# A change to a kernel

A Trainium2 kernel in raw Bass. Each change is traced through the code before it is run; then its result is given, and at the end why.

## The inputs

From the reference program:

~~~python
D_MODEL = 2048
BATCH = 1
SEQ = 256
DEPTH = 1
MEM_LEN = 256
MLA_HEADS = 8
MLA_NOPE_DIM = 128
MLA_ROPE_DIM = 64
MLA_QK_DIM = MLA_NOPE_DIM + MLA_ROPE_DIM
MLA_V_DIM = 128
MLA_Q_RANK = 512
MLA_KV_RANK = 256
SB_HEADS = 8
SB_HEAD_DIM = 128
MLA_OUT = MLA_HEADS * MLA_V_DIM
SB_OUT = SB_HEADS * SB_HEAD_DIM
D_MIX = MLA_OUT + SB_OUT
IN_SPLITS = (MLA_Q_RANK,
             MLA_Q_RANK + MLA_KV_RANK,
             MLA_Q_RANK + MLA_KV_RANK + MLA_ROPE_DIM,
             MLA_Q_RANK + MLA_KV_RANK + MLA_ROPE_DIM + SB_OUT,
             MLA_Q_RANK + MLA_KV_RANK + MLA_ROPE_DIM + 2 * SB_OUT)
IN_COLS = MLA_Q_RANK + MLA_KV_RANK + MLA_ROPE_DIM + 3 * SB_OUT
MEM_HEADS = 4
MEM_HEAD_DIM = 128
N_GROUPS = 4
EXPERTS_PER_GROUP = 8
N_EXPERTS = N_GROUPS * EXPERTS_PER_GROUP
TOP_K = 2
D_EXPERT = 512
Q_BLOCK = 128
ROPE_THETA = 10000.0
EPS = 1e-6
kernel_name = "hymba_mla_stickbreaking_hiermoe_block"
~~~

The reference program's inputs, by name, type and shape:

~~~text
x: float32 [1, 256, 2048]
mem: float32 [1, 256, 2048]
positions: int32 [1, 256]
norm_mix: float32 [1, 2048]
w_in: float32 [1, 2048, 3904]
norm_q_lat: float32 [1, 512]
w_q_b: float32 [1, 512, 1536]
norm_kv_lat: float32 [1, 256]
w_kv_b: float32 [1, 256, 2048]
norm_mla_out: float32 [1, 1024]
norm_sb_out: float32 [1, 1024]
w_out: float32 [1, 2048, 2048]
norm_mem_x: float32 [1, 2048]
norm_mem_src: float32 [1, 2048]
w_mem_q: float32 [1, 2048, 512]
w_mem_kv: float32 [1, 2048, 1024]
w_mem_o: float32 [1, 512, 2048]
norm_ffn: float32 [1, 2048]
w_group: float32 [1, 2048, 4]
b_group: float32 [1, 4]
w_expert_router: float32 [1, 2048, 32]
b_expert: float32 [1, 32]
w_gate: float32 [1, 32, 2048, 512]
w_up: float32 [1, 32, 2048, 512]
w_down: float32 [1, 32, 512, 2048]
norm_final: float32 [2048]
~~~

## The kernel

This version passes the check below. Parts that the changes do not touch are left out, as marked.

~~~python
from contextlib import ExitStack
import concourse.bass as bass
from concourse import mybir
F32 = mybir.dt.float32
F32R = mybir.dt.float32r
I32 = mybir.dt.int32
U32 = mybir.dt.uint32
ALU = mybir.AluOpType
ACT = mybir.ActivationFunctionType
AX = mybir.AxisListType.X
P = 128
SEQ, D = 256, 2048
TT = SEQ // P
KD = D // P
Q_RANK, KV_RANK, ROPE = 512, 256, 64
HEADS, HD = 8, 128
MEM_HEADS = 4
GROUPS, PER_GROUP = 4, 8
EXPERTS = GROUPS * PER_GROUP
FE = 512
# ... lines 21 to 26 stand in the diff
SC_MLA = float(HD + ROPE) ** -0.5
SC_SB = float(HD) ** -0.5
BLK = 3 * P
RING = 4
BY_GAIN = 3
X_PARTS = 4
MIX_TURNS = [(2,), (3, 4), (5,), (6,), (7,), (), (), ()]
UK = 2
UN = 512
Q_LAT, KV_LAT, SB_Q, SB_K, SB_V, Q_PE, Q_NOPE, K_NOPE, V_MLA = 0, 1, 2, 4, 6, 8, 9, 11, 13
MEM_K, MEM_V, W_OUT, MEM_Q, MEM_O, CHUNKS = 15, 16, 17, 25, 26, 30
def chunk_tiles(c):
# ... lines 39 to 44 left out
    return MEM_HEADS if c >= MEM_O else KD
def chunk_cols(c):
    return KV_RANK + ROPE if c == KV_LAT else UN
UNITS = []
# ... lines 49 to 68 left out
SPLIT_K = dict(SPLITS)
SPLIT_BANK = []
# ... lines 71 to 76 left out
def layer(nc, x, mem, positions, norm_mix, w_in, norm_q_lat, w_q_b, norm_kv_lat, w_kv_b,
# ... lines 78 to 82 left out
    def S(name):
        if name not in sems:
            sems[name] = ctx.enter_context(nc.semaphore(name))
        return sems[name]
    with ctx:
        base = nc.sbuf_base + (-nc.sbuf_base) % 64
        at = [base]
        limit = nc.sbuf_usable_end
        def place(name, shape, dt=F32, offset=None):
            size = 4
            for s in shape[1:]:
                size *= s
            if offset is None:
                offset = at[0]
                at[0] += size + (-size) % 64
            assert offset + size <= limit, (name, offset + size, limit)
            return nc.alloc_sbuf_tensor_at(name, shape, dt, offset=offset)
        x_res = place("x_res", [P, TT, D])
        a_hi_at = at[0]
        a_hi = place("a_hi", [P, KD, SEQ], F32R)
        a_lo_at = at[0]
        a_lo = place("a_lo", [P, KD, SEQ], F32R)
        w_at = at[0]
        w_raw = place("w_raw", [P, RING, UK, UN])
        w_hi = place("w_hi", [P, RING, UK, UN], F32R)
        w_lo = place("w_lo", [P, RING, UK, UN], F32R)
        nat = place("nat", [P, 2, TT, UN])
        km_t = place("km_t", [P, MEM_HEADS, SEQ])
        v_mem = place("v_mem", [P, TT, UN])
        ident = place("ident", [P, P])
# ... lines 113 to 118 stand in the diff
        before = sb_mask[:, 0:P]
        g_nat_at = at[0]
        g_nat = place("g_nat", [86, P])
        g_t = place("g_t", [P, 86])
        g_ffn = place("g_ffn", [P, KD])
        sums = place("sums", [P, 16])
# ... lines 125 to 130 stand in the diff
        rel = place("rel", [P, 2, TT])
        chunk_ss = place("chunk_ss", [P, TT, 4])
        head_ss = place("head_ss", [P, TT, 2, HEADS])
        head_junk = place("head_junk", [P, HD])
        n_iter = place("n_iter", [P, 4], I32)
        pos_i = place("pos_i", [P, TT], I32)
        e_at = at[0]
# ... lines 138 to 142 left out
        k_at = at[0]
# ... lines 144 to 146 left out
        o_at = at[0]
# ... lines 148 to 152 left out
        cq_lo = place("cq_lo", [P, 4, SEQ], F32R, offset=k_at + 4096)
        ckv_hi = place("ckv_hi", [P, 2, SEQ], F32R, offset=at[0])
        ckv_lo = place("ckv_lo", [P, 2, SEQ], F32R, offset=at[0] + 2048)
        gu = [place("gu0", [P, 2, 2, KD // 2, FE], offset=e_at),
              place("gu1", [P, 2, 2, KD // 2, FE], offset=w_at)]
        down0 = place("down0", [P, 2, D], offset=e_at + 4 * 16 * 1024)
        down1 = place("down1", [P, 2, D], offset=a_lo_at)
        a2_hi = place("a2_hi", [P, KD, SEQ], F32R, offset=e_at)
        a2_lo = place("a2_lo", [P, KD, SEQ], F32R, offset=e_at + 16 * 1024)
        at[0] -= (Q_RANK + KV_RANK + ROPE) * TT * 4
        p_mla = place("p_mla", [P, 2, BLK])
        pt_mla = place("pt_mla", [P, BLK])
        sb_e = place("sb_e", [P, BLK])
        sb_l = place("sb_l", [P, BLK])
        sb_b = place("sb_b", [P, 2, BLK])
        sb_m = place("sb_m", [P, BLK])
        sb_a = place("sb_a", [P, BLK])
# ... lines 170 to 176 left out
        o_mem = place("o_mem", [P, TT, UN], offset=w_at + 48 * 1024)
        memo_lo = place("memo_lo", [P, MEM_HEADS, SEQ], F32R, offset=w_at + 52 * 1024)
        h_t = place("h_t", [P, 2, 4, SEQ], offset=a_hi_at + 4096)
        junk1 = place("junk1", [P, UN], offset=e_at + 40 * 1024)
        junk2 = place("junk2", [P, UN], offset=a_hi_at + 12 * 1024)
        end_at = e_at + 80 * 1024
        w_r = place("w_r", [P, KD, 36], offset=end_at)
        b_r = place("b_r", [P, 36], offset=end_at + 2304)
        rt = place("rt", [P, 800], offset=end_at + 2496)
# ... lines 186 to 191 stand in the diff
        hot_f = place("hot_f", [P, 2, TT, SLOTS], offset=above_at)
        turned_6 = place("turned_6", [P, TT + 1, P], offset=mla_mask_at)
        comb = place("comb", [P, TT, NJ, SLOTS], offset=end_at + 6144)
        sg = place("sg", [P, P], offset=end_at + 6144 + 1024)
        act = place("act", [P, P], offset=end_at + 6144 + 1536)
        g_fin = place("g_fin", [P, D], offset=e_at)
        squares = place("squares", [P, UN], offset=w_at)
        squares_v = place("squares_v", [P, UN], offset=w_at + 2048)
        x_gain = place("x_gain", [P, BY_GAIN, UN], offset=w_at + 4096)
        comb_t, act_t = turned_6[:, 0:TT, :], turned_6[:, TT, :]
        h_nat = place("h_nat", [P, TT, KD, P], offset=a_hi_at)
        ps = [ctx.enter_context(nc.psum_tensor(f"ps{i}", [P, 512], F32)) for i in range(8)]
        def unit_src(c, i):
            rows = slice(i * UK * P, (i + 1) * UK * P)
            def cols(w, n0, n=UN):
                return w[0, rows, n0:n0 + n].rearrange("(k p) n -> p k n", p=P)
            def headed(w, width, h0, nh, lo, hi):
                return w[0, rows, h0 * width:(h0 + nh) * width].rearrange(
                    "(k p) (h c) -> p k h c", p=P, c=width)[:, :, :, lo:hi]
            if MEM_K <= c <= MEM_V:
                return [cols(w_mem_kv, (c - MEM_K) * UN)]
# ... lines 213 to 223 left out
            if c < MEM_Q:
                q, g = divmod(c - W_OUT, 2)
                rows = slice((g * HEADS + i * UK) * P, (g * HEADS + (i + 1) * UK) * P)
# ... lines 227 to 266 left out
        SS_MEM, SS_X, SS_Q, SS_KV, SS_A, SS_B, SS_X1, SS_X2, = range(0, 16, 2)
        block = ctx.enter_context(nc.Block())
        @block.sync
        def _(sp):
            def load_small():
                for gain, r0, rows in ((norm_mem_src, 16, 16), (norm_mem_x, 32, 16),
                                       (norm_q_lat, 48, 4), (norm_kv_lat, 52, 2), (norm_mla_out, 54, 8),
                                       (norm_sb_out, 62, 8), (norm_ffn, 70, 16)):
                    sp.dma_start(g_nat[r0:r0 + rows, :], gain[0].rearrange("(k p) -> k p", p=P)
                                 ).then_inc(S("gains_loaded"), 16)
                for t in range(TT):
                    sp.dma_start(pos_i[:, t:t + 1], positions[0, t * P:(t + 1) * P].rearrange(
                        "(p a) -> p a", a=1)).then_inc(S("pos_loaded"), 16)
                sp.dma_start(g_ffn[:, :], norm_ffn[0].rearrange("(p k) -> p k", k=KD)).then_inc(
                    S("ffn_gain_loaded"), 16)
            for u, (c, i) in enumerate(UNITS):
                if u < X_PARTS:
                    cols = slice(u * D // X_PARTS, (u + 1) * D // X_PARTS)
                    sp.dma_start(x_res[:, :, cols], x[0, :, cols].rearrange("(t p) d -> p t d", p=P)
# ... lines 286 to 288 left out
                if u >= RING:
                    sp.wait_ge(S("w_split"), u - RING + 1)
                dst = w_raw[:, u % RING, :, 0:chunk_cols(c)]
                (src,) = unit_src(c, i)
                if len(src.shape) == 4:
                    for k in range(UK):
                        sp.dma_start(dst[:, k, :].rearrange("p (h c) -> p h c", h=src.shape[2]),
# ... lines 296 to 309 stand in the diff
            def load_down(e, used=None):
                wd = w_down[0, e].rearrange("(j p) d -> p j d", p=P)
                for b, dst in enumerate((down0, down1)):
                    if used is not None:
                        sp.wait_ge(S(f"down_used{b}"), used)
                    for jj in range(2):
                        sp.dma_start(dst[:, jj, :], wd[:, 2 * b + jj, :]).then_inc(
                            S(f"down_loaded{2 * b + jj}"), 16)
            sp.wait_ge(S("w_used"), START[MEM_O])
# ... lines 319 to 330 stand in the diff
            load_down(AHEAD, AHEAD)
            with sp.Fori(0, (EXPERTS - AHEAD - 1) // 2) as i:
                for m in range(2):
                    e = 2 * i + AHEAD + 1 + m
                    load_gate_up(e, (AHEAD + 1 + m) % 2, 2 * i + AHEAD + m)
                    load_down(e, 2 * i + AHEAD + 1 + m)
            sp.wait_ge(S("routed"), 1)
            total = sp.value_load(n_iter[0:1, 0:1], min_val=EXPERTS, max_val=MAX_PASSES * EXPERTS)
            with sp.If(total > EXPERTS):
                with sp.Fori(EXPERTS - 1, total - 1, EXPERTS) as before_:
                    with sp.Fori(0, EXPERTS // 2) as i:
                        for side in range(2):
                            load_gate_up(2 * i + side, side, before_ + 2 * i + side)
                            load_down(2 * i + side, before_ + 2 * i + 1 + side)
            total_1 = sp.value_load(n_iter[0:1, 1:2], min_val=EXPERTS - 1,
                                    max_val=MAX_PASSES * EXPERTS - 1)
            sp.wait_ge(S("gu_used1"), total_1)
            sp.dma_start(g_fin[:, :], norm_final.rearrange("(a d) -> a d", a=1).to_broadcast([P, D])
                         ).then_inc(S("final_gain_loaded"), 16)
            for made, need, t, f in (("final", 2, 0, 0), ("final", NJ, 0, 1), ("final_scaled", 2, 1, 0)):
                sp.wait_ge(S(made), need)
                cols = slice(f * D // 2, (f + 1) * D // 2)
                sp.dma_start(out[0, t * P:(t + 1) * P, cols], x_res[:, t, cols]).then_inc(
                    S("stored"), 16)
            sp.wait_ge(S("final"), NJ + 1)
            sp.wait_ge(S("final_scaled"), BY_GAIN)
            cols = slice(D // 2, D)
            sp.dma_start(out[0, P:2 * P, cols], x_res[:, 1, cols]).then_inc(S("stored"), 16)
            sp.wait_ge(S("stored"), 16 * 2 * TT)
        @block.tensor
        def _(pe):
            def split_turn(name, src, k_from=0, k_to=None):
                k0, kn = SPLIT0[name], SPLIT_K[name]
                for kk in range(k_from // 2, (kn if k_to is None else k_to) // 2):
# ... lines 365 to 369 left out
                    for i in range(2):
                        for t in range(TT):
                            k = 2 * kk + i
                            mm = pe.transpose(ps[SPLIT_BANK[b]][:, i * SEQ + t * P:i * SEQ + (t + 1) * P],
                                              src[:, t, k * P:(k + 1) * P], ident[:, :])
                    mm.then_inc(S("split_turned"), 1)
            def out_turn(n):
# ... lines 377 to 380 left out
                for i in range(2):
                    for t in range(TT):
                        k = 2 * p + i
                        mm = pe.transpose(ps[SPLIT_BANK[b]][:, i * SEQ + t * P:i * SEQ + (t + 1) * P],
                                          o_cat[:, t, k * P:(k + 1) * P], ident[:, :])
                mm.then_inc(S("split_turned"), 1)
            def project_units(c, units, a0=0, hi=a_hi, lo=a_lo):
                kn, n = chunk_tiles(c), chunk_cols(c)
                acc = [ps[acc_bank(c) + t] for t in range(TT)]
                for i in units:
# ... lines 391 to 394 left out
                    pe.wait_ge(S("w_split"), u + 1)
                    for j in range(UK):
                        k = i * UK + j
                        for t in range(TT):
# ... lines 399 to 403 left out
                            mm = pe.matmul(acc[t][:, 0:n], xl, wh, start=False, stop=(k == kn - 1))
                    mm.then_inc(S("w_used"), 1)
            def project(c, a0=0, hi=a_hi, lo=a_lo):
                project_units(c, range(chunk_tiles(c) // UK), a0, hi, lo)
            def turn(c):
# ... lines 409 to 413 left out
                for b in range(1 if c == KV_LAT else 2):
# ... lines 415 to 418 left out
                    for i in range(1 if c == KV_LAT else 2):
                        for t in range(TT):
                            f = 2 * b + i
                            mm = pe.transpose(bank[:, i * SEQ + t * P:i * SEQ + (t + 1) * P],
                                              nat[:, j % 2, t, f * P:(f + 1) * P], ident[:, :])
                    mm.then_inc(S("turned"), 1)
# ... lines 425 to 470 left out
            def scores(h):
# ... lines 472 to 478 left out
                for t in range(TT):
# ... lines 480 to 483 left out
                    mm = pe.matmul(o, qpe_t[po:po + ROPE, h // 2, q], kpe_t[po:po + ROPE, 0:n],
                                   start=False, stop=True)
                mm.then_inc(S("mla_scored"), 1)
# ... lines 487 to 493 left out
            def turn_probs(h):
# ... lines 495 to 497 left out
                for i in range(3):
                    mm = pe.transpose(ps[4][:, i * P:(i + 1) * P], p_mla[:, h % 2, i * P:(i + 1) * P],
                                      ident[:, :])
                mm.then_inc(S("probs_turned"), 1)
# ... lines 502 to 510 left out
            def values(h):
# ... lines 512 to 515 left out
                for m, (ready, w, v) in enumerate((("probs_copied", pt_mla, v_mla),
# ... lines 517 to 522 left out
                    mm = pe.matmul(o[:, (2 * m + 1) * P:(2 * m + 2) * P], w[:, SEQ:BLK],
                                   v[:, 1, d], start=False, stop=True)
                mm.then_inc(S("o_made"), 1)
# ... lines 526 to 529 left out
            pe.wait_ge(S("split_lo"), SPLIT0["mem"] + KD)
# ... lines 531 to 566 left out
            pe.wait_ge(S("split_lo"), SPLIT0["memx"] + KD - 4)
# ... lines 568 to 571 left out
            pe.wait_ge(S("split_lo"), SPLIT0["memx"] + KD)
# ... lines 573 to 576 left out
            def mem_scores(h):
                for t in range(TT):
                    mm = pe.matmul(ps[h][:, t * SEQ:(t + 1) * SEQ], qm_t[:, h, t * P:(t + 1) * P],
                                   km_t[:, h, :], start=True, stop=True)
                mm.then_inc(S("mem_scores"), 1)
            def mem_turn(h):
# ... lines 583 to 585 left out
                for m in range(2):
                    for t in range(TT):
                        mm = pe.transpose(ps[4 + 3 * (h % 2)][:, m * SEQ + t * P:m * SEQ + (t + 1) * P],
                                          pm[:, h % 2, t, m * P:(m + 1) * P], ident[:, :])
                mm.then_inc(S("mem_pturned"), 1)
            def mem_values(h):
                pe.wait_ge(S("mem_pt"), h + 1)
                for t in range(TT):
                    for m in range(2):
                        mm = pe.matmul(ps[5 + t][:, h * HD:(h + 1) * HD],
                                       pmt[:, h % 2, m, t * P:(t + 1) * P],
                                       v_mem[:, m, h * HD:(h + 1) * HD], start=(m == 0), stop=(m == 1))
                mm.then_inc(S("mem_o"), 1)
# ... lines 599 to 609 left out
            def router_turn(q):
                pe.wait_ge(*chunk_out(MEM_O + q))
                for b in range(2):
                    if q >= 1:
                        pe.wait_ge(S("h_copied"), 4 * q - 2 + 2 * b)
                    for i in range(2):
                        for t in range(TT):
                            k = 4 * q + 2 * b + i
                            mm = pe.transpose(ps[4 + b][:, i * SEQ + t * P:i * SEQ + (t + 1) * P],
                                              x_res[:, t, k * P:(k + 1) * P], ident[:, :])
                    mm.then_inc(S("h_turned"), 1)
            def router_logits(q):
                pe.wait_ge(S("h_copied"), 4 * q + 4)
                for i in range(4):
                    k = 4 * q + i
                    for t in range(TT):
                        mm = pe.matmul(ps[6 + t][:, 0:36], h_t[:, q % 2, i, t * P:(t + 1) * P],
                                       w_r[:, k, :], start=(k == 0), stop=(k == KD - 1))
                mm.then_inc(S("logits"), 1)
# ... lines 629 to 639 left out
            pe.wait_ge(S("chosen"), 1)
            sel = rt[:, 528:528 + TT * EXPERTS]
            pe.wait_ge(*chunk_out(CHUNKS - 1))
            pe.matmul(ps[2][:, 0:TT * EXPERTS], before, sel, start=True, stop=False)
            pe.matmul(ps[2][:, EXPERTS:TT * EXPERTS], ones[:, :], sel[:, 0:EXPERTS], start=False,
                      stop=True).then_inc(S("ranked"), 1)
            pe.matmul(ps[3][:, 0:EXPERTS], ones[:, :], sel[:, 0:EXPERTS], start=True, stop=False)
# ... lines 647 to 673 stand in the diff
                        mm = pe.matmul(
                            ps[5][j * SLOTS:(j + 1) * SLOTS, 0:2 * P].rearrange(
# ... lines 676 to 681 stand in the diff
                return pe.matmul(ps[g][:, :], turned_6[rows, t, :], y_sb[rows, :], start=True, stop=True)
            def expert(n, side, loads, m=None):
                for b in range(2):
                    if m is not None:
                        if b == 0:
                            pe.wait_ge(S("y_copied"), n)
                        else:
                            pe.wait_ge(S("y_added"), TT * m + 1)
                        for g in range(NJ):
                            mm = combine(b, g)
                        mm.then_inc(S("combined"), 1)
                    if b == 0:
# ... lines 694 to 700 stand in the diff
                pe.wait_ge(S("act_ready"), n + 1)
                if m is not None:
                    pe.wait_ge(S("bank6_copied"), n)
                for t in range(TT):
                    mm = pe.transpose(ps[6][:, t * P:(t + 1) * P],
# ... lines 706 to 709 left out
                if m is not None:
                    pe.wait_ge(S("y_copied"), n)
                project_down(n)
                if m is not None:
                    pe.wait_ge(S("y_added"), TT * m + TT)
            def project_down(n):
                for b, w in enumerate((down0, down1)):
                    for jj in range(2):
                        j = 2 * b + jj
                        pe.wait_ge(S(f"down_loaded{j}"), 16 * (n + 1))
                        for g in range(NJ):
                            mm = pe.matmul(ps[7][g * SLOTS:(g + 1) * SLOTS, :],
                                           act_t[:, j * SLOTS:(j + 1) * SLOTS],
                                           w[:, jj, g * UN:(g + 1) * UN],
                                           start=(j == 0), stop=(j == NJ - 1))
                    mm.then_inc(S(f"down_used{b}"), 1)
            def last_expert(n, loads, m):
# ... lines 727 to 729 left out
                for b in range(2):
                    pe.wait_ge(*((S("y_copied"), n) if b == 0 else (S("y_added"), TT * m + 1)))
                    for g in range(NJ):
                        mm = combine(b, g)
                    mm.then_inc(S("combined"), 1)
# ... lines 735 to 743 left out
                for t in range(TT):
                    mm = pe.transpose(ps[6][:, t * P:(t + 1) * P],
# ... lines 746 to 753 left out
                for g in range(NJ):
                    rows = slice(g * SLOTS, (g + 1) * SLOTS)
                    pe.matmul(ps[g][:, :], turned_6[rows, 0, :], y_sb[rows, :], start=False,
                              stop=True).then_inc(S("last_combined"), 1)
                for g in range(NJ):
                    rows = slice(g * SLOTS, (g + 1) * SLOTS)
# ... lines 760 to 766 stand in the diff
            expert(0, 0, 1)
            with pe.Fori(0, pairs) as i:
                expert(2 * i + 1, 1, i + 1, 2 * i)
                expert(2 * i + 2, 0, i + 2, 2 * i + 1)
            last_expert(2 * pairs + 1, pairs + 1, 2 * pairs)
        @block.scalar
        def _(sc):
            done = [0]
            def rounded(upto):
                for u in range(done[0], min(upto, len(UNITS))):
                    c, i = UNITS[u]
                    n = chunk_cols(c)
                    per = sum(16 * (UK if len(unit_src(*UNITS[v])[0].shape) == 4 else 1)
# ... lines 780 to 783 left out
                    sc.activation(w_hi[:, u % RING, :, 0:n], w_raw[:, u % RING, :, 0:n],
                                  ACT.Copy).then_inc(S("w_rounded"), 1)
# ... lines 786 to 794 left out
            def split_head(name, g0, used=0, a0=0, hi=a_hi, k_from=0, k_to=None):
                k0, kn = SPLIT0[name], SPLIT_K[name]
                if used:
                    sc.wait_ge(S("w_used"), used)
# ... lines 799 to 836 left out
            sc.activation(g_t[:, 0:16], ps[2][:, 0:16], ACT.Copy).then_inc(S("gains_copied"), 1)
# ... lines 838 to 842 left out
            sc.activation(g_t[:, 16:86], ps[3][:, 16:86], ACT.Copy).then_inc(S("gains_copied"), 1)
# ... lines 844 to 851 left out
            sc.wait_ge(S("rstd"), 1)
# ... lines 853 to 878 left out
            sc.wait_ge(S("rstd"), 3)
# ... lines 880 to 904 left out
            sc.wait_ge(S("rstd"), 4)
            for i in range(HEADS + 1):
                rounded(START[MEM_K] + 2 * i + RING)
                if i >= 1:
# ... lines 909 to 912 left out
                    sc.activation(pt_mla[:, :], ps[4][:, 0:BLK], ACT.Copy).then_inc(
# ... lines 914 to 961 left out
            sc.wait_ge(S("rstd"), 6)
            to_nat(MEM_Q, SS_X1)
            sc.wait_ge(S("w_used"), START[MEM_O])
            for i in range(MEM_HEADS + 1):
# ... lines 966 to 975 left out
                if i >= 1:
# ... lines 977 to 980 left out
                    sc.activation(pmt[:, h % 2].rearrange("p m t -> p (m t)"),
                                  ps[4 + 3 * (h % 2)][:, :],
                                  ACT.Copy).then_inc(S("mem_pt"), 1)
# ... lines 984 to 993 left out
            for i in (2, 3):
                sc.activation(h_t[:, 1, i, :], ps[5][:, i % 2 * SEQ:(i % 2 + 1) * SEQ], ACT.Copy,
                              scale=g_t[:, 82 + i:83 + i]).then_inc(S("h_copied"), 1)
            sc.wait_ge(S("rstd"), 7)
            sc.wait_ge(S("w_used"), len(UNITS))
            sc.wait_ge(S("logits"), 4)
            for t in range(TT):
                sc.activation(h_nat[:, t], x_res[:, t, :].rearrange("q (p k) -> q k p", k=KD), ACT.Copy,
                              scale=rstd[:, SS_X2 + t:SS_X2 + t + 1]).then_inc(S(f"h_ready{t}"), 1)
            sc.wait_ge(S("logits_ready"), 1)
            sc.activation(rt[:, 664:672], rt[:, 656:664], ACT.Exp).then_inc(S("group_exp"), 1)
            sc.wait_ge(S("second_gap"), 1)
            sc.activation(rt[:, 674:676], rt[:, 672:674], ACT.Exp).then_inc(S("second_exp"), 1)
            def slots_copy(n, first=False):
# ... lines 1008 to 1014 stand in the diff
                    sc.wait_ge(S("act_ready"), n)
                sc.activation(sg[:, :], ps[5][:, 0:P], ACT.Silu).then_inc(S("silu"), 1)
                slots_copy(n + 1)
                sc.wait_ge(S("bank6_turned"), n + 1)
                if m is not None:
                    sc.wait_ge(S("combined"), TT * m + TT)
                    sc.wait_ge(S("down_used1"), n)
                sc.activation(turned_6[:, :, :], ps[6][:, 0:(TT + 1) * P].rearrange(
                    "p (t a) -> p t a", t=TT + 1), ACT.Copy).then_inc(S("bank6_copied"), 1)
                sc.wait_ge(S("down_used1"), n + 1)
                sc.activation(y_sb[:, :], ps[7][:, :], ACT.Copy).then_inc(S("y_copied"), 1)
            slots_copy(0, first=True)
# ... lines 1027 to 1040 left out
            sc.activation(turned_6[:, :, :], ps[6][:, 0:(TT + 1) * P].rearrange(
                "p (t a) -> p t a", t=TT + 1), ACT.Copy).then_inc(S("bank6_copied"), 1)
            sc.wait_ge(S("down_used1"), last + 1)
            sc.activation(y_sb[:, :], ps[7][:, :], ACT.Copy).then_inc(S("y_copied"), 1)
# ... lines 1045 to 1057 left out
            for g in range(BY_GAIN):
                sc.wait_ge(S("gain_applied"), g + 1)
                sc.activation(x_res[:, 1, g * UN:(g + 1) * UN], x_gain[:, g, :], ACT.Copy,
                              scale=rstd[:, 1:2]).then_inc(S("final_scaled"), 1)
        @block.vector
        def _(ve):
            done = [0]
            steps = [0]
            def link(ins):
                steps[0] += 1
                ins.then_inc(S("vector_step"), 1)
                ve.wait_ge(S("vector_step"), steps[0])
# ... lines 1070 to 1077 left out
            def split_rest(name, g0, a0=0, hi=a_hi, lo=a_lo, k_from=0, k_to=None):
                k0, kn = SPLIT0[name], SPLIT_K[name]
                for k in range(k_from, kn if k_to is None else k_to):
                    b, i = (k0 + k) // 2, k % 2
                    ve.wait_ge(S("split_hi"), k0 + k - i + 2)
# ... lines 1083 to 1096 left out
            def copy_turned(c):
                dst = None if c == KV_LAT else turned_dst(c)
# ... lines 1099 to 1193 left out
            for i in range(HEADS + 1):
                split_w(START[MEM_K] + 2 * i + RING)
                if i >= 1:
                    h = i - 1
                    ve.wait_ge(S("sb_later"), h + 1)
                    ve.tensor_tensor(sb_b[:, h % 2], ps[5][:, 0:BLK], sb_b[:, h % 2],
                                     ALU.add).then_inc(S("sb_summed"), 1)
                if i < HEADS:
# ... lines 1202 to 1205 left out
                    ve.scalar_tensor_tensor(out=p_mla[:, h % 2], in0=ps[0][:, 0:BLK], scalar=SC_MLA,
                                            in1=mla_mask[:, :], op0=ALU.mult, op1=ALU.add).then_inc(
# ... lines 1208 to 1222 left out
                    ve.scalar_tensor_tensor(out=sb_m[:, :], in0=ps[1][:, 0:BLK],
                                            scalar=-SC_SB, in1=sb_b[:, h % 2], op0=ALU.mult,
                                            op1=ALU.add).then_inc(S("sb_logs"), 1)
# ... lines 1226 to 1276 left out
            def x_sums(col, squares_):
                ve.wait_ge(S("x_squared"), squares_)
                ve.tensor_reduce(sums[:, col:col + TT].rearrange("p (t a) -> p t a", a=1),
                                 chunk_ss[:, :, :], AX, ALU.add).then_inc(S("sums_made"), 1)
            def memx_rests(q):
                split_rest("memx", 32, hi=a2_hi, lo=a2_lo, k_from=4 * q, k_to=4 * q + 4)
            ve.wait_ge(S("rstd"), 5)
# ... lines 1284 to 1325 left out
            def field(a, *dims):
                n = 1
                for d in dims:
                    n *= d
                v = rt[:, a:a + n]
                names = "abcd"[:len(dims)]
                if len(dims) > 1:
                    v = v.rearrange(f"p ({' '.join(names)}) -> p {' '.join(names)}",
                                    **{m: d for m, d in zip(names, dims)})
                return v
            def bc(v, *shape):
                return v.to_broadcast([P, *shape])
            lg = field(0, TT, 40)
            el, gl, gl8 = lg[:, :, 0:EXPERTS], lg[:, :, EXPERTS:36], lg[:, :, EXPERTS:40]
            gm8, em8 = field(80, TT, 8), field(96, TT, 8)
            off_group, in_group = field(112, TT, EXPERTS), field(176, TT, EXPERTS)
            tmpr = field(112, 2, TT, EXPERTS)
            row = field(240, TT, EXPERTS)
            picks = field(400, 2, TT, EXPERTS)
            sel = field(528, TT, EXPERTS)
            base_row = field(592, TT, EXPERTS)
# ... lines 1347 to 1353 stand in the diff
            ve.wait_ge(S("logits"), 4)
            ve.wait_ge(S("router_consts"), 3)
            for t in range(TT):
                ins = ve.scalar_tensor_tensor(out=lg[:, t, 0:36], in0=ps[6 + t][:, 0:36],
                                              scalar=rstd[:, SS_X2 + t:SS_X2 + t + 1],
                                              in1=b_r[:, :], op0=ALU.mult, op1=ALU.add)
# ... lines 1360 to 1365 left out
            ve.tensor_tensor(gx, gl, bc(gm8[:, :, 0:1], TT, GROUPS), ALU.subtract).then_inc(
                S("logits_ready"), 1)
            link(ins)
            link(ve.tensor_tensor(off_group, bc(group_of.rearrange("p (a e) -> p a e", a=1), TT, EXPERTS),
                                  bc(gi[:, :, 0:1], TT, EXPERTS), ALU.not_equal))
            link(ve.scalar_tensor_tensor(out=in_group, in0=off_group, scalar=-3.0e38, in1=el,
                                         op0=ALU.mult, op1=ALU.add))
# ... lines 1373 to 1378 left out
            for i in range(2):
                ins = ve.tensor_tensor(picks[:, i],
                                       bc(iota32[:, :].rearrange("p (a e) -> p a e", a=1), TT, EXPERTS),
                                       bc(ei[:, :, i:i + 1], TT, EXPERTS), ALU.is_equal)
            link(ins)
            ve.tensor_tensor(sel, picks[:, 0], picks[:, 1], ALU.add).then_inc(S("chosen"), 1)
            ve.tensor_tensor(gap.rearrange("p (t a) -> p t a", a=1), em8[:, :, 1:2], em8[:, :, 0:1],
                             ALU.subtract).then_inc(S("second_gap"), 1)
            def gates():
                ve.wait_ge(S("group_exp"), 1)
                ve.wait_ge(S("second_exp"), 1)
                link(ve.tensor_reduce(gsum, gexp, AX, ALU.add))
                link(ve.tensor_scalar(den, r2, 1.0, None, ALU.add))
# ... lines 1392 to 1401 stand in the diff
                                         in1=base_row, op0=ALU.mult, op1=ALU.add))
            flat = row.rearrange("p t e -> p (t e)").rearrange("p (a n) -> p a n", a=1)
            link(ve.tensor_tensor(tmpr.rearrange("p i t e -> p i (t e)"),
                                  picks.rearrange("p i t e -> p i (t e)"),
                                  bc(flat, 2, TT * EXPERTS), ALU.mult))
            link(ve.tensor_reduce(rel[:, :, :].rearrange("p i t -> p (i t)").rearrange(
                "p (i a) -> p i a", a=1), tmpr.rearrange("p i t e -> p (i t) e"), AX, ALU.add))
            def pick_hot(n):
                it = iota32[:, :].rearrange("p (a s) -> p a s", a=1)
                rb = rel[:, :, :].rearrange("p i t -> p (i t)").rearrange("p (i a) -> p i a", a=1)
                ve.tensor_tensor(hot_f[:, :, :, :].rearrange("p i t s -> p (i t) s"),
                                 bc(it, 2 * TT, SLOTS), bc(rb, 2 * TT, SLOTS),
                                 ALU.is_equal).then_inc(S("pick_hot"), 1)
                ve.wait_ge(S("pick_hot"), n + 1)
                ve.tensor_tensor(hot[:, :, :], hot_f[:, 0], hot_f[:, 1], ALU.add).then_inc(
                    S("hot_ready"), 1)
# ... lines 1418 to 1431 left out
            def expert(n, m=None):
# ... lines 1433 to 1438 left out
                for t in range(TT):
                    ve.scalar_tensor_tensor(
                        out=comb[:, t], in0=bc(hot_f[:, 1, t:t + 1, :], NJ, SLOTS),
                        scalar=gate_w[:, 1, t:t + 1], in1=bc(comb_0[:, t:t + 1, :], NJ, SLOTS),
                        op0=ALU.mult, op1=ALU.add).then_inc(S("comb_ready"), 1)
                ve.wait_ge(S("gathered"), n + 1)
                ve.wait_ge(S("comb_ready"), TT * (n + 1))
                ve.tensor_scalar(rel[:, :, :], rel[:, :, :], -float(SLOTS), None,
                                 ALU.add).then_inc(S("rel_moved"), 1)
# ... lines 1448 to 1470 left out
            ve.tensor_copy(n_iter[:, :], cnt[:, 0:4]).then_inc(S("routed"), 1)
# ... lines 1472 to 1486 left out
            for t in range(TT):
                ve.scalar_tensor_tensor(
                    out=comb[:, t], in0=bc(hot_f[:, 1, t:t + 1, :], NJ, SLOTS),
                    scalar=gate_w[:, 1, t:t + 1], in1=bc(comb_0[:, t:t + 1, :], NJ, SLOTS),
                    op0=ALU.mult, op1=ALU.add).then_inc(S("comb_ready"), 1)
# ... lines 1492 to 1496 left out
            for g in range(NJ):
                ve.wait_ge(S("last_combined"), NJ + g + 1)
                xs = x_res[:, 1, g * UN:(g + 1) * UN]
                ve.tensor_tensor(xs, ps[NJ + g][:, :], xs, ALU.add).then_inc(S("last_added"), 1)
            ve.wait_ge(S("final_squared"), NJ)
            ve.tensor_reduce(sums[:, 0:1], chunk_ss[:, 0, :], AX, ALU.add).then_inc(
# ... lines 1503 to 1513 left out
            ve.tensor_reduce(sums[:, 1:2], chunk_ss[:, 1, :], AX, ALU.add).then_inc(
# ... lines 1515 to 1528 left out
        def _(gp):
            steps = [0]
            def link(ins):
                steps[0] += 1
                ins.then_inc(S("gp_step"), 1)
                gp.wait_ge(S("gp_step"), steps[0])
# ... lines 1535 to 1557 left out
            def norms(cols, width, made, count):
# ... lines 1559 to 1563 left out
                ins.then_inc(S("rstd"), 1)
# ... lines 1565 to 1599 left out
            gp.wait_ge(S("rstd"), 7)
# ... lines 1601 to 1634 left out
~~~

## The check

Each version is built for the chip and then run in the instruction-level simulator with its race detector on. The run must end, and the outputs must be finite and agree with the reference within bounds. A version can fail by a data race, a semaphore race, a deadlock, NaN or inf, wrong values, a read of memory that it has not written, or a refusal by the build. The simulator fills memory that was never written with NaN and refuses most reads of bytes that still belong to an earlier tile.

## Change 1, to the kernel above

~~~diff
--- before.py
+++ after.py
@@ -21,6 +21,7 @@
 SLOTS = 32
 NJ = P // SLOTS
 MAX_PASSES = SEQ // SLOTS
+FIRST_PIECES = [(0, 2), (2, 4), (4, 8)]
 AHEAD = 3
 PASS_ROWS = EXPERTS * SLOTS
 EPS = 1e-6
@@ -113,6 +114,7 @@
         ones = place("ones", [P, P])
         above_at = at[0]
         above = place("above", [P, P])
+        sb_mask_at = at[0]
         sb_mask = place("sb_mask", [P, BLK])
         mla_mask_at = at[0]
         mla_mask = place("mla_mask", [P, BLK])
@@ -125,6 +127,7 @@
         rstd = place("rstd", [P, 16])
         rope_cs = place("rope_cs", [P, 2, TT, ROPE // 2])
         small = place("small", [P, 64])
+        hot_0 = place("hot_0", [P, TT, SLOTS])
         minus_half = place("minus_half", [P, TT])
         iota32 = place("iota32", [P, SLOTS])
         gate_w = place("gate_w", [P, 2, TT])
@@ -186,6 +189,7 @@
         top_i = place("top_i", [P, 2, TT, 8], U32, offset=end_at + 5696)
         xe = place("xe", [P, KD, SLOTS], offset=end_at)
         x_slots = place("x_slots", [P, UN], offset=end_at + 2048)
+        x_slots_0 = place("x_slots_0", [P, UN], offset=sb_mask_at)
         y_sb = place("y_sb", [P, UN], offset=end_at + 4096)
         comb_0 = place("comb_0", [P, TT, SLOTS], offset=g_nat_at)
         hot = place("hot", [P, TT, SLOTS], offset=g_nat_at + 256)
@@ -296,14 +300,15 @@
                                      src[:, k]).then_inc(S(f"w_loaded{u % RING}"), 16)
                 else:
                     sp.dma_start(dst, src).then_inc(S(f"w_loaded{u % RING}"), 16)
-            def load_gate_up(e, side, used=None, halves=(0, 1)):
+            def load_gate_up(e, side, used=None, halves=(0, 1), sides=(0, 1)):
                 wg = w_gate[0, e].rearrange("(p k) f -> p (k f)", k=KD)
                 wu = w_up[0, e].rearrange("(p k) f -> p (k f)", k=KD)
                 half = KD // 2 * FE
                 for b in halves:
                     if used is not None:
                         sp.wait_ge(S(f"gu_used{b}"), used)
-                    for m, w in enumerate((wg, wu)):
+                    for m in sides:
+                        w = (wg, wu)[m]
                         sp.dma_start(gu[side][:, b, m].rearrange("p k f -> p (k f)"),
                                      w[:, b * half:(b + 1) * half]).then_inc(
                                          S(f"gu_loaded{side}{b}"), 16)
@@ -319,12 +324,22 @@
             sp.wait_ge(S("mem_scores"), MEM_HEADS)
             load_gate_up(0, 0)
             load_down(0)
+            sp.wait_ge(S("w_split"), len(UNITS))
+            load_gate_up(1, 1, halves=(0,), sides=(0,))
             sp.wait_ge(S("w_used"), len(UNITS))
-            sp.wait_ge(S("w_split"), len(UNITS))
-            load_gate_up(1, 1)
-            for e in range(2, AHEAD):
-                load_gate_up(e, e % 2, e - 1)
-                load_down(e - 1, e - 1)
+            load_gate_up(1, 1, halves=(0,), sides=(1,))
+            load_gate_up(1, 1, halves=(1,))
+            for n, (k0, k1) in enumerate(FIRST_PIECES):
+                if k1 < KD // 2:
+                    sp.wait_ge(S("first_used"), n + 1)
+                else:
+                    sp.wait_ge(S("gu_used0"), 1)
+                for m, w in enumerate((w_gate, w_up)):
+                    sp.dma_start(gu[0][:, 0, m, k0:k1, :].rearrange("p k f -> p (k f)"),
+                                 w[0, 2].rearrange("(p k) f -> p (k f)", k=KD)[:, k0 * FE:k1 * FE]
+                                 ).then_inc(S("gu_loaded00"), 16)
+            load_gate_up(2, 0, 1, halves=(1,))
+            load_down(1, 1)
             load_gate_up(AHEAD, AHEAD % 2, AHEAD - 1, halves=(0,))
             load_down(AHEAD - 1, AHEAD - 1)
             load_gate_up(AHEAD, AHEAD % 2, AHEAD - 1, halves=(1,))
@@ -647,27 +662,33 @@
             pe.matmul(ps[3][:, 0:EXPERTS], ones[:, :], sel[:, EXPERTS:TT * EXPERTS], start=False,
                       stop=True).then_inc(S("counted"), 1)
             def gather(n, first=False):
-                pe.wait_ge(S("hot_ready"), n + 1)
                 if first:
                     pe.wait_ge(S("h_copied"), 16)
                 else:
+                    pe.wait_ge(S("hot_ready"), n + 1)
                     pe.wait_ge(S("xe_ready"), n)
                 for t in range(TT):
                     if first:
-                        pe.wait_ge(S(f"h_ready{t}"), 1)
+                        pe.wait_ge(S("hot_0_ready"), t + 1)
                     for g in range(NJ):
-                        mm = pe.matmul(ps[4][g * SLOTS:(g + 1) * SLOTS, :], hot[:, t, :],
-                                       h_nat[:, t, 4 * g:4 * g + 4, :].rearrange("p k d -> p (k d)"),
+                        if first:
+                            h, rows = hot_0[:, t, :], x_res[:, t, :].rearrange(
+                                "q (p k) -> q k p", k=KD)[:, 4 * g:4 * g + 4, :]
+                        else:
+                            h, rows = hot[:, t, :], h_nat[:, t, 4 * g:4 * g + 4, :].rearrange(
+                                "p k d -> p (k d)")
+                        mm = pe.matmul(ps[4][g * SLOTS:(g + 1) * SLOTS, :], h, rows,
                                        start=(t == 0), stop=(t == TT - 1))
                 mm.then_inc(S("gathered"), 1)
-            def gather_turn(n):
+            def gather_turn(n, slots=x_slots):
                 pe.wait_ge(S("slots_copied"), n + 1)
                 for j in range(NJ):
-                    mm = pe.transpose(ps[4][:, j * P:(j + 1) * P], x_slots[:, j * P:(j + 1) * P],
+                    mm = pe.transpose(ps[4][:, j * P:(j + 1) * P], slots[:, j * P:(j + 1) * P],
                                       ident[:, :])
                 mm.then_inc(S("slots_turned"), 1)
-            def gate_up(b, side, loads):
-                pe.wait_ge(S(f"gu_loaded{side}{b}"), 32 * loads)
+            def gate_up(b, side, loads, first=False):
+                more = 32 * (len(FIRST_PIECES) - 1) if side == 0 and b == 0 and not first else 0
+                pe.wait_ge(S(f"gu_loaded{side}{b}"), 32 * loads + more)
                 for kk in range(KD // 2):
                     k = b * (KD // 2) + kk
                     for j in range(NJ):
@@ -676,6 +697,8 @@
                                 "s (m f) -> s m f", m=2),
                             xe[:, k, :], gu[side][:, b, :, kk, j * P:(j + 1) * P],
                             start=(k == 0), stop=(k == KD - 1))
+                    if first and k + 1 in (FIRST_PIECES[0][1], FIRST_PIECES[1][1]):
+                        mm.then_inc(S("first_used"), 1)
                 mm.then_inc(S(f"gu_used{b}"), 1)
             def combine(t, g):
                 rows = slice(g * SLOTS, (g + 1) * SLOTS)
@@ -694,7 +717,10 @@
                         pe.wait_ge(S("xe_ready"), n + 1)
                         if m is not None:
                             pe.wait_ge(S("act_ready"), n)
-                    gate_up(b, side, loads)
+                    gate_up(b, side, loads, first=m is None)
+                if m is None:
+                    for t in range(TT):
+                        pe.wait_ge(S(f"h_ready{t}"), 1)
                 gather(n + 1)
                 gather_turn(n + 1)
                 pe.wait_ge(S("comb_ready"), TT * (n + 1))
@@ -760,7 +786,7 @@
                     pe.matmul(ps[NJ + g][:, :], turned_6[rows, 1, :], y_sb[rows, :], start=True,
                               stop=True).then_inc(S("last_combined"), 1)
             gather(0, first=True)
-            gather_turn(0)
+            gather_turn(0, x_slots_0)
             pe.wait_ge(S("routed"), 1)
             pairs = pe.value_load(n_iter[0:1, 2:3], min_val=EXPERTS // 2 - 1,
                                   max_val=MAX_PASSES * EXPERTS // 2 - 1)
@@ -1008,7 +1034,8 @@
                 sc.wait_ge(S("gathered"), n + 1)
                 if not first:
                     sc.wait_ge(S("slots_turned"), n)
-                sc.activation(x_slots[:, :], ps[4][:, :], ACT.Copy).then_inc(S("slots_copied"), 1)
+                dst = x_slots_0 if first else x_slots
+                sc.activation(dst[:, :], ps[4][:, :], ACT.Copy).then_inc(S("slots_copied"), 1)
             def expert(n, m=None):
                 sc.wait_ge(S("gu_used1"), n + 1)
                 if m is not None:
@@ -1347,7 +1374,7 @@
             gx, gexp = field(656, TT, GROUPS), field(664, TT, GROUPS)
             gap, r2 = field(672, TT), field(674, TT)
             gsum, den = field(676, TT, 1), field(678, TT)
-            cnt = field(704, 8)
+            cnt, sel_rstd = field(704, 8), field(684, TT)
             group_of, row0 = field(712, EXPERTS), field(744, EXPERTS)
             gi, ei = top_i[:, 0], top_i[:, 1]
             ve.wait_ge(S("rstd"), 7)
@@ -1392,10 +1419,17 @@
                 link(ve.tensor_tensor(den, den, gsum.rearrange("p t a -> p (t a)"), ALU.mult))
                 link(ve.reciprocal(gate_w[:, 0, :], den))
                 link(ve.tensor_tensor(gate_w[:, 1, :], gate_w[:, 0, :], r2, ALU.mult))
+            ve.wait_ge(S("chosen"), 1)
+            link(ve.tensor_tensor(sel_rstd, sel[:, :, 0:1].rearrange("p t a -> p (t a)"),
+                                  rstd[:, SS_X2:SS_X2 + TT], ALU.mult))
             ve.wait_ge(S("ranked"), 1)
             rank = ps[2][:, 0:TT * EXPERTS].rearrange("p (t e) -> p t e", t=TT)
             r0 = row0.rearrange("p (a e) -> p a e", a=1)
-            ve.tensor_tensor(base_row, rank, bc(r0, TT, EXPERTS), ALU.add)
+            link(ve.tensor_tensor(base_row, rank, bc(r0, TT, EXPERTS), ALU.add))
+            for t in range(TT):
+                ve.tensor_scalar(hot_0[:, t, :], iota32[:, :], base_row[:, t, 0:1],
+                                 sel_rstd[:, t:t + 1], ALU.is_equal, ALU.mult).then_inc(
+                                     S("hot_0_ready"), 1)
             link(ve.tensor_scalar(row, rank, -(SLOTS - 1) / 2.0, 1.0 / SLOTS, ALU.add, ALU.mult))
             link(ve.tensor_scalar(row, row, magic, -magic, ALU.add, ALU.add))
             link(ve.scalar_tensor_tensor(out=row, in0=row, scalar=float(SLOTS * EXPERTS - SLOTS),
~~~

### Trace

1. Hunks, in order.
- `FIRST_PIECES = [(0, 2), (2, 4), (4, 8)]`.
- `sb_mask_at` records the offset of `sb_mask`.
- New `hot_0` [P, 2, 32], placed after `small`.
- New `x_slots_0` [P, 512] at `sb_mask_at`.
- `load_gate_up` gains `sides`.
- SP: expert 1's gate half 0 loads after `w_split` only. Expert 2's half 0 loads in three pieces behind `first_used` and `gu_used0`, all on `gu_loaded00`.
- `gather(first)` uses `hot_0`, strided `x_res` and `hot_0_ready`. It drops the `hot_ready` and `h_ready` waits.
- `gather_turn` takes a source. `gate_up` adds `more`.
- `gate_up(first)` increments `first_used`.
- `expert(0)` waits on `h_ready{t}` before `gather(1)`.
- `gather_turn(0, x_slots_0)`.
- `slots_copy(first)` writes `x_slots_0`.
- `sel_rstd = field(684, TT)`.
- DVE builds `sel_rstd` and `hot_0`.

2. Does `x_slots_0` hit live data? `sb_mask` is 384·4 = 1536 B and `mla_mask` follows it. The 2048 B of `x_slots_0` cover all of `sb_mask` and `mla_mask_at` 0..511, which is `turned_6[:, 0, :]`. The last reader of `before` is the `ranked` matmul. The chain runs `ranked` → DVE `hot_0_ready` → PE gather → `gathered` → ScalarE write, so the mask is dead by then. ScalarE later writes `turned_6` after `bank6_turned` ≥ 1. That matmul-attached increment follows `gather_turn(0)` on PE, and the Trainium skill ("PSUM — Partial Sum Buffer") states that matmuls start and complete in program order. Closed.

3. Early load of expert 1. `gu1` sits at `w_at` with shape [2, 2, 8, 512]. `gu1[:, 0, 0]` is 8·512·4 = 16 KiB, and `w_raw` is 4·2·512·4 = 16 KiB, an exact overlay. `w_split` ≥ `len(UNITS)` is the semaphore that already frees `w_raw` slots in the ring. The other three pieces cover `w_hi`, `w_lo` and the area from +48 KiB (`o_mem`, `memo_lo`), and they still follow `w_used` ≥ `len(UNITS)`. `gu_loaded10` totals 16 + 16 = 32, which matches expert 1's wait of 32·1. Ordered.

4. Counts of `gu_loaded00`. Expert 0 adds 32. Expert 2 adds 3 pieces × 2 DMAs × 16 = 96, giving 128.
- Expert 0 has `first=True`, so `more` = 0 and the wait is 32.
- Expert 2 (i = 0, loads 2) waits 64 + 64 = 128.
- Expert 4 (loads 3) waits 96 + 64 = 160 = 128 + 32.
- Expert 30 (loads 16) waits 512 + 64 = 576 = 128 + 14·32.

Can a later DMA fill an earlier wait? The first piece needs `first_used` ≥ 1, which comes after PE passed its wait for 32. Expert 4's load waits `gu_used0` ≥ 3, which expert 2 raises after its wait for 128. Each wait value is therefore the total of everything issued so far. `last_expert` is left out; its side is odd, so `more` is 0 there.

5. `first_used`. In `expert(0)` with b = 0, k runs 0..7 and `k + 1 in (2, 4)` holds at k = 1 and k = 3. With b = 1, k + 1 runs 9..16 and never matches. That gives two increments. SP waits for 1 before piece (0, 2) and for 2 before piece (2, 4). For (4, 8), `k1 < 8` is false, so it waits `gu_used0` ≥ 1. The increment sits on the j = 3 matmul of k = 1 or k = 3. All readers of kk ≤ k come earlier in matmul order, and later matmuls read other kk rows. At k = 7 the matmul carries only `gu_used0`, so no instruction carries two increments. The source columns `k0*FE:k1*FE` match the destination rows k0:k1 of half 0. The old loop's `load_gate_up(2, 0, 1)` second half and `load_down(1, 1)` are both kept.

6. DVE additions. `sel_rstd` is `rt` 684..685, between `den` (678..679) and `cnt` (704), so it is free.
- It reads `sel` after the new `wait_ge(chosen, 1)`, and `rstd` after the `rstd` ≥ 7 wait.
- The product is linked, and `base_row` is now linked too, so both pointer scalars are complete before use.
- Both scalars are fp32 [P, 1] in SBUF, starting at partition 0. The Trainium skill ("DVE: scalar operands, raw-bit mode, write accounting and state across instructions") requires only a shared dtype.
- `iota32` was already read for `picks`.

7. Values. The old first gather used `hot` = one-hot of `rel` against 0..31, times `h_nat` = x·rstd. The new `hot_0` = (iota == rank₀ + row0[0]) · sel₀ · rstd, times raw x.
- `PASS_ROWS = EXPERTS * SLOTS` and the step of `-SLOTS` per expert imply row0[e] = 32e, so row0[0] = 0. The writer of `row0` is left out.
- A token with rank ≥ 32 matches no iota value, as it should for pass 0.
- An unselected token is multiplied by 0.
- The view `"q (p k) -> q k p"` is the one that fills `h_nat`, and it has 4·128 = 512 moving elements. Its later dims step 1 and 16 elements inside the row, with dim 0 as the partition, in fp32 SBUF. Such an operand is legal, with the same layout as before.

8. Dropped `h_ready` wait: what else did it order? It stood for `rstd` ≥ 7, `w_used` complete and `logits` ≥ 4.
- `hot_0_ready` follows DVE's own waits on `rstd` ≥ 7 and `logits` ≥ 4.
- For `x_res`, PE itself waits `chunk_out(CHUNKS - 1)` before the `ranked` matmul, so x is final.
- For `ps[4]`, `h_copied` ≥ 16 is kept.
- For `h_nat`, its first reader is now `gather(1)`, and the `h_ready` waits are placed directly before it.
- The next `x_res` write needs `combined`, which comes after gather(0) on PE.

Nothing is left open here.

9. Dropped `hot_ready` wait: aliases on `rt`. `end_at + 2496` onward is `rt`. `x_slots` (2048..4095) overlaps `rt` columns 0..399, which hold `row` and `tmpr`. The old wait protected the first copy against that overlap, and `x_slots_0` now avoids it. `slots_copy(1)` follows gather(1), which needs `hot_ready` ≥ 2, so it is safe. `xe` (0..2047) overlaps `w_r`, which is dead after `logits`. `y_sb` (4096..6143) and `comb` are written later, behind `comb_ready`. The writer of `xe` is left out.

10. Does `gathered` ≥ 1 arriving early break DVE? `pick_hot(1)` overwrites `hot`, whose first version now has no PE reader. `rel_moved` waits `gathered` and `comb_ready`, both still raised. ScalarE's new read of `ps[4]` runs alongside DVE's read of `ps[2]`, which are different banks. The second DVE `hot` write follows linked or waited DVE steps, as far as printed.

11. Deadlock? SP's `first_used` wait needs `expert(0)`, which needs `gu_loaded00` = 32 (already issued), `routed` and `xe_ready`. None of these depends on later SP work. `h_ready` is raised on ScalarE before `slots_copy(0)`. No cycle forms.

12. Space. `hot_0` adds 256 B and shifts `e_at`. `end_at` ends at `act` + 512 = `end_at` + 8192. The total needs lines that are left out, so no sum is formed.

13. Weighing. No fault follows from the printed lines. The riskiest new access is the piecewise DMA into `gu[0][:, 0, m, k0:k1]` while expert 0 still reads later rows. It is closed by `sp.wait_ge(S("first_used"), n + 1)` and by the counts of step 4. A residual risk is a race flagged on the `x_slots_0` alias or the 256 B of growth. The forecast is a pass.

Verdict before the run: it passes the check (chance of passing: 77 in 100).

### Result

The version passed the check. It also gave the right result on a Trainium2 chip.

## Why change 1 passed

A near version failed with a data race:

~~~text
RaceCondition: Single-core race (core 0)
WRITE(x_slots_126) without proper synchronization with prior op READ(rt_123) which is DVE instruction #447, but this WRITE is only synchronized with DVE instructions through #443.
Prior Instruction I-5829 : DVE TensorTensor wait:S[vector_step]>=68 out=[dt.float32@rt_123_set+112:[[800, 128], [1, 128]]] in=[dt.float32@rt_123_set+400:[[800, 128], [1, 128]], dt.float32@rt_123_set+240:[[800, 128], [0, 2], [1, 64]]] op=AluOpType.mult  update:S[vector_step]++1
[cut]
~~~

From that version to this one:

~~~diff
--- before.py
+++ after.py
@@ -115,4 +115,5 @@
         above_at = at[0]
         above = place("above", [P, P])
+        sb_mask_at = at[0]
         sb_mask = place("sb_mask", [P, BLK])
         mla_mask_at = at[0]
@@ -162,5 +163,4 @@
         a2_hi = place("a2_hi", [P, KD, SEQ], F32R, offset=e_at)
         a2_lo = place("a2_lo", [P, KD, SEQ], F32R, offset=e_at + 16 * 1024)
-        print("e_at",e_at-base,"end_at",e_at+81920-base,"at",at[0]-base,"limit",limit-base)
         at[0] -= (Q_RANK + KV_RANK + ROPE) * TT * 4
         p_mla = place("p_mla", [P, 2, BLK])
@@ -190,4 +190,5 @@
         xe = place("xe", [P, KD, SLOTS], offset=end_at)
         x_slots = place("x_slots", [P, UN], offset=end_at + 2048)
+        x_slots_0 = place("x_slots_0", [P, UN], offset=sb_mask_at)
         y_sb = place("y_sb", [P, UN], offset=end_at + 4096)
         comb_0 = place("comb_0", [P, TT, SLOTS], offset=g_nat_at)
@@ -680,8 +681,8 @@
                                        start=(t == 0), stop=(t == TT - 1))
                 mm.then_inc(S("gathered"), 1)
-            def gather_turn(n):
+            def gather_turn(n, slots=x_slots):
                 pe.wait_ge(S("slots_copied"), n + 1)
                 for j in range(NJ):
-                    mm = pe.transpose(ps[4][:, j * P:(j + 1) * P], x_slots[:, j * P:(j + 1) * P],
+                    mm = pe.transpose(ps[4][:, j * P:(j + 1) * P], slots[:, j * P:(j + 1) * P],
                                       ident[:, :])
                 mm.then_inc(S("slots_turned"), 1)
@@ -786,5 +787,5 @@
                               stop=True).then_inc(S("last_combined"), 1)
             gather(0, first=True)
-            gather_turn(0)
+            gather_turn(0, x_slots_0)
             pe.wait_ge(S("routed"), 1)
             pairs = pe.value_load(n_iter[0:1, 2:3], min_val=EXPERTS // 2 - 1,
@@ -1034,5 +1035,6 @@
                 if not first:
                     sc.wait_ge(S("slots_turned"), n)
-                sc.activation(x_slots[:, :], ps[4][:, :], ACT.Copy).then_inc(S("slots_copied"), 1)
+                dst = x_slots_0 if first else x_slots
+                sc.activation(dst[:, :], ps[4][:, :], ACT.Copy).then_inc(S("slots_copied"), 1)
             def expert(n, m=None):
                 sc.wait_ge(S("gu_used1"), n + 1)
~~~

The weakest place was the first `slots_copy`. The change drops `pe.wait_ge(S("hot_ready"), n + 1)` from the first gather, so `gathered` ≥ 1 now follows only `h_copied` ≥ 16 and `hot_0_ready`, the latter of which DVE raises before it finishes `row`, `tmpr` and `rel`.

`x_slots` lies at `end_at + 2048` to 4095 and `rt` starts at `end_at + 2496`, so `x_slots` covers `rt` columns 0 to 399. The near version still copied into `x_slots`. Its message names WRITE(`x_slots_126`) against I-5829, which reads `rt_123_set+240` (`row`) and writes `+112` (`tmpr`), both inside that range. The write was ordered after DVE #443 only, the read was #447. In the original kernel the `hot_ready` wait protected this copy, since `pick_hot` follows the linked `tmpr` product.

The line that keeps it right is `dst = x_slots_0 if first else x_slots`, with `gather_turn(0, x_slots_0)` reading it back. `x_slots_0` overlays `sb_mask`, whose last printed reader, the first matmul of the `ranked` pair, precedes `hot_0_ready`. It also covers the first 512 bytes at `mla_mask_at`, that is `turned_6[:, 0, :]`, which ScalarE writes only after its wait on `slots_turned` ≥ 1 in `slots_copy(1)`. Later copies into `x_slots` follow `gather(1)`, which waits `hot_ready` ≥ 2.

The rule comes from the message and the Trainium skill ("Trainium Architecture — The Big Picture"): engines are ordered only through semaphores, so aliased bytes need a wait chain to their last access. The near version on a chip: not run.

The trace in hindsight. Step 9 decided it: it found `x_slots` over `rt` columns 0 to 399, unprotected once `hot_ready` went, which is the pair in the near version's message.

Step 5 is false in "later matmuls read other kk rows": half 1 runs kk 0 to 7 again. Those matmuls read `gu[side][:, 1]`, so the half index keeps them off the pieces.

Step 9 is false in placing the write of `comb` behind `comb_ready`: that write is what raises `comb_ready`. It does no harm, since `comb` starts at `end_at + 6144`, past `rt` and `top_i`.

Step 6 called `rt` 684..685 free with the writers of `rt` left out. Step 7 inferred row0[0] = 0. Steps 4, 9, 10 and 12 rested on left-out lines (`last_expert`, the `xe` writer, DVE's `expert`, the space total). The pass settles the space, the `x_slots_0` alias in the checker, and `hot_0`'s values for these inputs.

To carry over. When a change removes or moves a wait so that a stage starts earlier, list every buffer written downstream of that wait and compare its byte range with the tensors placed over it by `offset=`. Each overlap needs a remaining semaphore chain, or on the same engine an explicit drain, from the other tensor's last access before that write, or a different destination.
